# A change to a kernel

A Trainium2 kernel in raw Bass. Each change is traced through the code before it is run; then its result is given, and at the end why.

## The inputs

From the reference program:

~~~python
D_MODEL = 1024
BATCH = 1
SEQ = 256
DEPTH = 2
CHUNK = 64
N_A_LAYERS = DEPTH // 2
N_B_LAYERS = DEPTH - N_A_LAYERS
HEAD_DIM = 64
N_HEADS_A = D_MODEL // HEAD_DIM
N_HEADS_B = D_MODEL // HEAD_DIM
N_KV_HEADS_B = 4
GROUP_B = N_HEADS_B // N_KV_HEADS_B
WINDOW = 128
WINDOW_CHUNKS = WINDOW // CHUNK
Q_BLOCK = 128
D_FF = 2816
RMS_EPS = 1e-6
MACARON_WEIGHT = 0.5
N_NORMS = 6
kernel_name = "yoco_fox_swa_sink_macaron"
_drawn_inputs = setup_inputs
def setup_inputs(seed: int = 0) -> dict:
    key = jax.random.key(seed)
    ks = jax.random.split(key, 16)
    D, F = D_MODEL, D_FF
    hd_a = N_HEADS_A * HEAD_DIM
    hd_b = N_HEADS_B * HEAD_DIM
    kv_b = N_KV_HEADS_B * HEAD_DIM
    nrm = lambda k, shape, fan_in: jax.random.normal(k, shape, jnp.float32) * fan_in ** -0.5
    return {
        "x": jax.random.normal(ks[0], (BATCH, SEQ, D), jnp.float32),
        "ffn_w_gate": nrm(ks[1], (DEPTH, 2, D, F), D),
        "ffn_w_up": nrm(ks[2], (DEPTH, 2, D, F), D),
        "ffn_w_down": nrm(ks[3], (DEPTH, 2, F, D), F),
        "norm_g": 1.0 + 0.05 * jax.random.normal(ks[4], (DEPTH, N_NORMS, D), jnp.float32),
        "a_w_in": nrm(ks[5], (N_A_LAYERS, D, 3 * hd_a + N_HEADS_A), D),
        "a_b_f": jax.random.uniform(ks[6], (N_A_LAYERS, N_HEADS_A), jnp.float32, 1.0, 6.0),
        "a_w_o": nrm(ks[7], (N_A_LAYERS, hd_a, D), hd_a),
        "kv_norm_g": 1.0 + 0.05 * jax.random.normal(ks[8], (D,), jnp.float32),
        "b_w_kv": nrm(ks[9], (D, 2 * kv_b), D),
        "b_w_q": nrm(ks[10], (N_B_LAYERS, D, hd_b), D),
        "b_sinks": 0.5 * jax.random.normal(ks[11], (N_B_LAYERS, N_HEADS_B), jnp.float32),
        "b_w_o": nrm(ks[12], (N_B_LAYERS, hd_b, D), hd_b),
    }
def setup_inputs(seed=0):
    import zlib
    import numpy as np
    out = dict(_drawn_inputs(seed))
    spreads = {}
    factors = {}
    for name, (base, spread) in spreads.items():
        noise = np.random.default_rng([zlib.crc32(name.encode()), seed]).standard_normal(out[name].shape)
        drawn = base * np.exp(spread * noise) if base else spread * noise
        out[name] = __import__('jax').numpy.asarray(drawn.astype(out[name].dtype))
    for name, factor in factors.items():
        out[name] = (out[name] * factor).astype(out[name].dtype)
    return out
~~~

## The kernel

This version passes the check below. Parts that the changes do not touch are left out, as marked.

~~~python
from contextlib import ExitStack
import numpy as np
import concourse.bass as bass
from concourse import mybir
F32 = mybir.dt.float32
F32R = mybir.dt.float32r
ALU = mybir.AluOpType
ACT = mybir.ActivationFunctionType
AX = mybir.AxisListType
P = 128
NB = 2
D = 1024
DC = D // P
# ... lines 14 to 16 left out
DH = 64
H = D // DH
PAIRS = H // 2
KVH = 4
COLS = 512
RING = 3
DMAS = 2
EPS = 1e-6
SEG = 3 * P
MASKED = -1.0e38
FAR = 1.0e38
GAINS = 3
GU = (0, 1)
HT = 2
Y = 4
SC = (0, 1)
# ... lines 33 to 38 stand in the diff
    ident = np.eye(P)
    tri = k <= s
    diag = np.where(s <= k, 0.0, MASKED)
    causal = np.concatenate([diag, np.zeros((P, P)), diag], 1)
    q0, q1, keys = k, k + P, np.arange(2 * P)[None, :]
    def band(q, key):
        near = (key // 64 <= q // 64) & (key // 64 >= q // 64 - 1)
        return np.where(near, np.abs(q - key), FAR)
    dist = np.concatenate([band(q0, keys[:, :P]), band(q1, keys)], 1)
    return np.concatenate([ident, tri, np.ones((P, P)), causal, dist], 1).astype(np.float32)
def trunk(nc, x_in, w_gate, w_up, w_down, norm_g, a_w_in, a_b_f, a_w_o, kv_norm_g, b_w_kv, b_w_q,
          b_sinks, b_w_o, tables, out):
    ctx = ExitStack()
    with ctx:
# ... lines 53 to 56 left out
        w_raw = sb("w_raw", [P, RING, 4, COLS])
        w_hi = sb("w_hi", [P, RING, 4, COLS], F32R)
        w_lo = sb("w_lo", [P, RING, 4, COLS], F32R)
# ... lines 60 to 63 left out
        xt_hi = sb("xt_hi", [P, 2, DC, NB * P], F32R)
        xt_lo = sb("xt_lo", [P, 2, DC, NB * P], F32R)
        ht_hi = sb("ht_hi", [P, 2, NB * P], F32R)
        ht_lo = sb("ht_lo", [P, 2, NB * P], F32R)
        zeros = sb("zeros", [P, COLS], F32R)
        rows = sb("rows", [P, NB, COLS])
        silu = rows[:, 0, :].rearrange("p (t f) -> p t f", t=NB)
        hid = rows[:, 1, :].rearrange("p (t f) -> p t f", t=NB)
        v_rows = sb("v_rows", [P, NB, D])
        q_t = sb("q_t", [P, PAIRS, NB * P])
        k_t = sb("k_t", [P, PAIRS, NB * P])
# ... lines 75 to 103 left out
        ps = ctx.enter_context(nc.psum_tensor("ps", [P, 8, 512], F32))
        raw_landed = [sem(f"raw_landed{i}") for i in range(RING)]
        hi_ready, lo_ready, unit_used = sem("hi_ready"), sem("lo_ready"), sem("unit_used")
# ... lines 107 to 117 left out
        ht_hi_ready, ht_ready, y0_ready = sem("ht_hi_ready"), sem("ht_ready"), sem("y0_ready")
        f_raw, f_rows_ready, f_t_raw, fz_ready, fe_ready = (sem("f_raw"), sem("f_rows_ready"), sem("f_t_raw"),
                                                            sem("fz_ready"), sem("fe_ready"))
# ... lines 121 to 123 left out
        cb_raw, decay_ready, sc_raw, logits_done = (sem("cb_raw"), sem("decay_ready"), sem("sc_raw"),
                                                    sem("logits_done"))
        neg_mx_ready, exp_ready, probs_ready = sem("neg_mx_ready"), sem("exp_ready"), sem("probs_ready")
        pt_raw, pt_ready, ot_raw, ot_hi_ready, ot_ready = (sem("pt_raw"), sem("pt_ready"), sem("ot_raw"),
                                                           sem("ot_hi_ready"), sem("ot_ready"))
        N_FFN, N_FOX, N_KV, N_SWA = 3 * STEPS, 16, 2, 8
        U_FFN0 = 0
        U_FOX = U_FFN0 + N_FFN
        U_FFN1 = U_FOX + N_FOX
# ... lines 133 to 137 left out
        QK = [0, 4, 6, 10]
        V = [2, 8]
        F_OUT, S_OUT = 12, 4
        ROW_ORDER = ["qk0", "v0", "qk1", "qk2", "v1", "qk3", "kv", "q0", "q1"]
        TURN_ORDER = ["qk0", "qk1", "qk2", "qk3", "kv", "q0", "q1"]
        FFN_PREP = [0, 2, 4, 6]
        P_FOX, P_KV, P_SWA = 1, 3, 5
        VERSION = [0, 1, 2, 3, 3, 4, 5]
        GAIN_ROWS = [(0, 0), (0, 1), (0, 2), (0, 3), (0, 4), (0, 5), None, (1, 0), (1, 1), (1, 2), (1, 3), (1, 4),
                     (1, 5)]
        PRE = [0, 2, 4, 6, 7, 9, 11]
        POST = [1, 3, 5, 8, 10, 12]
        SUBLAYERS = len(POST)
# ... lines 151 to 156 stand in the diff
        @block.sync
        def _(sp):
            def load_gain(m):
                before = m - GAINS
                if before >= 0 and before in PRE:
                    sp.wait_ge(xg_ready, QS * (PRE.index(before) + 1))
                elif before >= 0:
                    sp.wait_ge(x_ready, NB * (POST.index(before) + 1))
                row = GAIN_ROWS[m]
                src = kv_norm_g if row is None else norm_g[row[0], row[1]]
                sp.dma_start(gains[:, m % GAINS, :], src.partition_broadcast(P)).then_inc(gain_landed[m % GAINS], 16)
            def load(u, pieces, i=0):
                if u >= RING or looped(i):
                    sp.wait_ge(lo_ready, u - RING + 1 + 3 * i)
                for dst, src in pieces:
                    sp.dma_start(dst, src).then_inc(raw_landed[u % RING], 16)
            def columns(u, w, cols, half):
                width = COLS // len(cols)
                load(u, [(w_raw[:, u % RING, :, n * width:(n + 1) * width],
                          w[half * 4 * P:(half + 1) * 4 * P, col:col + width].rearrange("(k p) n -> p k n", p=P))
                         for n, col in enumerate(cols)])
# ... lines 178 to 186 left out
            def ffn(f, next_gains):
# ... lines 188 to 190 left out
                gate_up(u + 2, l, j, 0, 1)
                gate_up(u + 3, l, j, 1, 1)
                down(u + 4, l, j, 0)
                for m in next_gains:
                    load_gain(m)
                with sp.Fori(1, STEPS - 1) as i:
                    gate_up(u + 2, l, j, 0, i + 1, i)
                    gate_up(u + 3, l, j, 1, i + 1, i)
                    down(u + 4, l, j, i, i)
# ... lines 200 to 206 stand in the diff
                    load_gain(0)
            ffn(0, [1, 2])
            fox_units = sorted([(QK[g], [g * 2 * P, D + g * 2 * P]) for g in range(4)]
                               + [(V[g], [2 * D + g * COLS, 2 * D + g * COLS + COLS // 2]) for g in range(2)])
            for u, cols in fox_units:
                for half in range(2):
                    columns(U_FOX + u + half, a_w_in[0], cols, half)
                if u == V[0]:
                    load_gain(3)
                    load_gain(4)
            output_projection(U_FOX + F_OUT, a_w_o[0])
            ffn(1, [5, 6, 7])
            for half in range(2):
                columns(U_KV + half, b_w_kv, [0, COLS // 2], half)
            ffn(2, [8, 9])
            for n in range(4):
                columns(U_SWA + n, b_w_q[0], [(n // 2) * COLS, (n // 2) * COLS + COLS // 2], n % 2)
            load_gain(10)
            load_gain(11)
            output_projection(U_SWA + S_OUT, b_w_o[0])
# ... lines 227 to 258 left out
        def _(act):
            act.dma_start(table[:, :], tables).then_inc(table_landed, 16)
            def split(u, i=0):
                act.wait_ge(raw_landed[u % RING], DMAS * 16 * (u // RING + 1) + DMAS * 16 * i)
                if u >= RING or looped(i):
                    act.wait_ge(unit_used, u - RING + 1 + 3 * i)
                nc.scalar.activation(w_hi[:, u % RING], w_raw[:, u % RING], ACT.Copy).then_inc(hi_ready, 1)
# ... lines 266 to 280 left out
            def xt_parts(k, t):
                for half in range(2):
                    n = 2 * t + half
                    act.wait_ge(xt_raw, QS * k + n + 1)
                    nc.scalar.activation(xt_hi[:, k % 2, 4 * half:4 * half + 4, t * P:(t + 1) * P],
                                         ps[:, n, :].rearrange("p (c t) -> p c t", t=P),
                                         ACT.Copy).then_inc(xt_hi_ready, 1)
            def boundary(b, last_unit, k):
                act.wait_ge(y0_ready, b + 1)
                square(ps[:, Y:Y + 2, :], ss_y[:, 0:1], sq_y_ready, NB * b + 1)
                if k is not None:
                    split(last_unit + 2)
                act.wait_ge(unit_used, last_unit + 1)
                square(ps[:, Y + 2:Y + 4, :], ss_y[:, 1:2], sq_y_ready, NB * b + 2)
# ... lines 295 to 298 left out
            def silu_step(f, u, n, i=0, first=False):
                for t in range(NB):
                    if t == 0:
                        act.wait_ge(gu0_ready, n + 1 + i)
                    else:
                        act.wait_ge(unit_used, u + 1 + 3 * i)
# ... lines 305 to 310 left out
            def ht_part(n, i=0):
                act.wait_ge(ht_raw, n + 1 + i)
                nc.scalar.activation(ht_hi[:, :, :], ps[:, HT, :].rearrange("p (c t) -> p c t", c=2),
                                     ACT.Copy).then_inc(ht_hi_ready, 1)
# ... lines 315 to 332 left out
            def rows_out(last_unit, dst, bank=ROWS[0]):
                act.wait_ge(unit_used, last_unit + 1)
                act.wait_ge(r_x_ready, NB * VERSION[P_FOX if last_unit < U_FFN1 else P_SWA] + NB)
                nc.scalar.activation(dst, ps[:, bank, :], ACT.Copy, scale=r_x[:, 0:1]).then_inc(rows_act, 1)
            def heads_out(name, dst, scale):
                act.wait_ge(rows_t, made(TURN_ORDER, name))
                nc.scalar.activation(dst, ps[:, ROWS[0], :].rearrange("p (c t) -> p c t", c=2), ACT.Copy,
                                     scale=scale).then_inc(heads_act, 1)
            def exps(pair):
                b, s, windowed = pair % 2, pair % 3, pair >= PAIRS
                act.wait_ge(neg_mx_ready, pair + 1)
                for j in range(2):
                    for t, cols in enumerate((slice(0, P), slice(P, SEG))):
                        last = nc.scalar.activation(probs[:, s, j, cols], probs[:, s, j, cols], ACT.Exp,
                                                    bias=neg_mx[:, b, j, t:t + 1], accum_out=sums[:, b, j, t:t + 1])
                if windowed:
                    last = nc.scalar.activation(sink_e[:, b], sink_d[:, b], ACT.Exp)
                last.then_inc(exp_ready, 1)
            def probs_t_out(pair):
                act.wait_ge(pt_raw, pair + 1)
                if pair >= 2:
                    act.wait_ge(ot_raw, pair - 1)
                for j in range(2):
                    last = nc.scalar.activation(probs_t[:, pair % 2, j, :], ps[:, PTB[j], 0:SEG], ACT.Copy)
# ... lines 357 to 364 stand in the diff
            xt_parts(0, 1)
            square_x(0)
            act.dma_start(wf_raw[:, :, :], a_w_in[0, :, 3 * D:3 * D + H].rearrange("(k p) h -> p k h", p=P))\
               .then_inc(small_landed, 16)
            act.dma_start(bf[:, :], a_b_f[0].partition_broadcast(P)).then_inc(small_landed, 16)
            act.dma_start(sinks[:, :], b_sinks[0].partition_broadcast(P)).then_inc(small_landed, 16)
            ffn(0)
            U = U_FOX
            act.wait_ge(small_landed, 48)
            act.wait_ge(zeros_ready, 3)
# ... lines 375 to 442 stand in the diff
            split(U_FFN2)
            act.wait_ge(unit_used, U_KV + 2)
            act.wait_ge(r_x_ready, NB * VERSION[P_KV] + NB)
            for twin in range(2):
                nc.scalar.activation(rows[:, 0, :].rearrange("p (h s d) -> p h s d", s=2, d=DH)[:, :, twin, :],
                                     ps[:, ROWS[0], 0:KVH * DH].rearrange("p (h d) -> p h d", d=DH), ACT.Copy,
                                     scale=r_x[:, 0:1])
            nc.scalar.activation(v_rows[:, 0, 0:KVH * DH], ps[:, ROWS[0], KVH * DH:COLS], ACT.Copy,
                                 scale=r_x[:, 0:1]).then_inc(rows_act, 1)
            split(U_FFN2 + 1)
            xt_parts(4, 0)
            xt_parts(4, 1)
            heads_out("kv", k_t[:, 0:2, :], 1.0)
            ffn(2)
            U = U_SWA
# ... lines 458 to 479 stand in the diff
            boundary(5, U_FFN3 + N_FFN - 1, None)
        @block.vector
        def _(dve):
            steps = [0]
            def chained(ins):
                steps[0] += 1
                ins.then_inc(dve_step, 1)
                dve.wait_ge(dve_step, steps[0])
            def split(u, i=0):
                dve.wait_ge(hi_ready, u + 1 + 3 * i)
                nc.vector.tensor_tensor(w_lo[:, u % RING], w_raw[:, u % RING], w_hi[:, u % RING].bitcast(F32),
                                        ALU.subtract).then_inc(lo_ready, 1)
            def gain(m, half):
                dve.wait_ge(gain_landed[m % GAINS], 16 * (m // GAINS + 1))
                return gains[:, m % GAINS, half * COLS:(half + 1) * COLS]
            def pregain(k, t, half):
                cols = slice(half * COLS, (half + 1) * COLS)
                nc.vector.tensor_tensor(xg[:, t, cols], x[:, t, cols], gain(PRE[k], half), ALU.mult)\
                  .then_inc(xg_ready, 1)
            def post(b, k, t):
                dve.wait_ge(r_y_ready, NB * b + t + 1)
                for half in range(2):
                    cols = slice(half * COLS, (half + 1) * COLS)
                    chained(nc.vector.scalar_tensor_tensor(
                        out=xg[:, t, cols], in0=ps[:, Y + 2 * t + half, :], scalar=r_y[:, t:t + 1],
# ... lines 505 to 513 left out
            def xt_parts(k, t):
                for half in range(2):
# ... lines 516 to 518 left out
                    nc.vector.tensor_tensor(xt_lo[cols], ps[:, n, :].rearrange("p (c t) -> p c t", t=P),
                                            xt_hi[cols].bitcast(F32), ALU.subtract).then_inc(xt_ready, 1)
# ... lines 521 to 556 left out
            def rows_out(last_unit, dst, bank=ROWS[1]):
                dve.wait_ge(unit_used, last_unit + 1)
                dve.wait_ge(r_x_ready, NB * VERSION[P_FOX if last_unit < U_FFN1 else P_SWA] + NB)
                nc.vector.tensor_scalar(dst, ps[:, bank, :], r_x[:, 1:2], None, ALU.mult).then_inc(rows_dve, 1)
            def heads_out(name, dst, scale):
                dve.wait_ge(rows_t, made(TURN_ORDER, name))
                nc.vector.tensor_scalar(dst, ps[:, ROWS[1], :].rearrange("p (c t) -> p c t", c=2), scale, None,
                                        ALU.mult).then_inc(heads_dve, 1)
            def logits(pair):
                p, b, s, windowed = pair % PAIRS, pair % 2, pair % 3, pair >= PAIRS
                if not windowed:
                    dve.wait_ge(cb_raw, p + 1)
                    spread = ps[:, CB, :].rearrange("p (h s) -> p h s", h=2)
# ... lines 570 to 574 left out
                    last.then_inc(decay_ready, 1)
                    dve.wait_ge(decay_ready, p + 1)
# ... lines 577 to 579 left out
                for j in range(2):
                    h = 2 * p + j
                    if windowed:
                        slope = float(np.float32(2.0) ** np.float32(-8.0 * (h + 1) / H))
                        last = nc.vector.scalar_tensor_tensor(out=probs[:, s, j, :], in0=dist, scalar=-slope,
                                                              in1=ps[:, SC[j], 0:SEG], op0=ALU.mult, op1=ALU.add)
                    else:
                        for t, cols in enumerate((slice(0, P), slice(P, SEG))):
                            last = nc.vector.scalar_tensor_tensor(
                                out=probs[:, s, j, cols], in0=ps[:, SC[j], cols], scalar=c_tok[:, t, h:h + 1],
                                in1=decay[:, j, cols], op0=ALU.add, op1=ALU.add)
                last.then_inc(logits_done, 1)
                dve.wait_ge(logits_done, pair + 1)
# ... lines 593 to 599 left out
            def normalise(pair):
                b, s = pair % 2, pair % 3
                dve.wait_ge(exp_ready, pair + 1)
                if pair >= PAIRS:
                    chained(nc.vector.tensor_tensor(sums[:, b], sums[:, b], sink_e[:, b], ALU.add))
                chained(nc.vector.reciprocal(recip[:, b], sums[:, b]))
                for j in range(2):
                    for t, cols in enumerate((slice(0, P), slice(P, SEG))):
                        last = nc.vector.tensor_scalar(probs[:, s, j, cols], probs[:, s, j, cols],
                                                       recip[:, b, j, t:t + 1], None, ALU.mult)
# ... lines 610 to 617 stand in the diff
                    pregain(0, t, half)
                split(t)
                xt_parts(0, t)
            ffn(0)
            U = U_FOX
            dve.wait_ge(wf_hi_ready, 1)
            nc.vector.tensor_tensor(wf_lo[:, :, 0:H], wf_raw[:, :, :], wf_hi[:, :, 0:H].bitcast(F32),
# ... lines 625 to 631 stand in the diff
                last = nc.vector.scalar_tensor_tensor(out=fz[:, 0, t, :], in0=f_tok[:, t, :], scalar=r_x[:, t:t + 1],
                                                      in1=bf[:, :], op0=ALU.mult, op1=ALU.add)
            chained(last)
# ... lines 635 to 694 stand in the diff
            split(U_FFN2)
            for t in range(NB):
                dve.wait_ge(xt_raw, QS * P_KV + 2 * t + 2)
                for half in range(2):
                    pregain(4, t, half)
            dve.wait_ge(unit_used, U_KV + 2)
            dve.wait_ge(r_x_ready, NB * VERSION[P_KV] + NB)
            for twin in range(2):
                nc.vector.tensor_scalar(rows[:, 1, :].rearrange("p (h s d) -> p h s d", s=2, d=DH)[:, :, twin, :],
                                        ps[:, ROWS[1], 0:KVH * DH].rearrange("p (h d) -> p h d", d=DH), r_x[:, 1:2],
                                        None, ALU.mult)
            nc.vector.tensor_scalar(v_rows[:, 1, 0:KVH * DH], ps[:, ROWS[1], KVH * DH:COLS], r_x[:, 1:2], None,
                                    ALU.mult).then_inc(rows_dve, 1)
            split(U_FFN2 + 1)
            xt_parts(4, 0)
            xt_parts(4, 1)
            heads_out("kv", k_t[:, 2:4, :], 1.0)
            ffn(2)
            U = U_SWA
# ... lines 714 to 735 stand in the diff
            post(5, None, 0)
            post(5, None, 1)
        @block.tensor
        def _(pe):
            def transpose_x(k, t):
                for half in range(2):
                    pe.wait_ge(xg_ready, QS * k + 2 * t + half + 1)
                    for c in range(4):
# ... lines 744 to 752 stand in the diff
                    nc.tensor.matmul(ps[:, bank, :], xt_hi[left], w_lo[:, slot, k, :], start=False, stop=False)
                    last = nc.tensor.matmul(ps[:, bank, :], xt_lo[left], w_hi[:, slot, k, :], start=False, stop=stop)
                return last
            def unit(u, parity, half, banks, block0_done=None, i=0):
                pe.wait_ge(lo_ready, u + 1 + 3 * i)
                last = half_unit(u, 0, parity, half, banks[0])
                if block0_done is not None:
                    last.then_inc(block0_done, 1)
                half_unit(u, 1, parity, half, banks[1]).then_inc(unit_used, 1)
            def first_units(k, u, parity, banks, block0_done=None):
                for t in range(NB):
                    transpose_x(k, t)
                    for half in range(2):
                        pe.wait_ge(xt_ready, QS * k + 2 * t + half + 1)
                        pe.wait_ge(lo_ready, u + half + 1)
                        last = half_unit(u + half, t, parity, half, banks[t])
                        if t == 1:
                            last.then_inc(unit_used, 1)
                    if t == 0 and block0_done is not None:
                        last.then_inc(block0_done, 1)
            def clear_y():
                for bank in range(Y, Y + 4):
                    nc.tensor.matmul(ps[:, bank, :], zeros[:, 0:P], zeros[:, :], start=True, stop=False,
# ... lines 776 to 783 left out
            def down_part(u, t, c, stop=False):
                slot, tokens = u % RING, slice(t * P, (t + 1) * P)
                for left, w in ((ht_hi, w_hi), (ht_hi, w_lo), (ht_lo, w_hi)):
                    for half in range(2):
                        last = nc.tensor.matmul(ps[:, Y + 2 * t + half, :], left[:, c, tokens],
# ... lines 789 to 791 left out
            def down(u, n, i=0):
                pe.wait_ge(ht_ready, n + 1 + i)
                pe.wait_ge(lo_ready, u + 1 + 3 * i)
# ... lines 795 to 797 left out
                last.then_inc(unit_used, 1)
            def ffn(f, meanwhile=None):
# ... lines 800 to 804 left out
                with pe.Fori(0, STEPS - 2) as i:
                    transpose_h(n, i)
                    unit(u + 2, 0, 0, GU, i=i)
                    unit(u + 3, 0, 1, GU, block0_done=gu0_ready, i=i)
# ... lines 809 to 811 left out
                unit(u + 29, 0, 0, GU)
                unit(u + 30, 0, 1, GU, block0_done=gu0_ready)
                pe.wait_ge(ht_ready, n + 1)
                pe.wait_ge(lo_ready, u + 32)
                ht_free = [down_part(u + 31, 0, 0), down_part(u + 31, 0, 1), down_part(u + 31, 1, 0),
                           down_part(u + 31, 1, 1)]
                ht_free[-1].then_inc(unit_used, 1)
                transpose_h(n + 1)
                pe.wait_ge(ht_ready, n + 2)
                pe.wait_ge(lo_ready, u + 33)
                down_part(u + 32, 0, 0)
                down_part(u + 32, 0, 1, stop=True).then_inc(y0_ready, 1)
                down_part(u + 32, 1, 0)
                down_part(u + 32, 1, 1, stop=True).then_inc(unit_used, 1)
            def project(u, banks=ROWS, halves=(0, 1)):
                for half in halves:
                    unit(u + half, 1, half, banks)
            def rows_done(name):
                pe.wait_ge(rows_act, made(ROW_ORDER, name))
                pe.wait_ge(rows_dve, made(ROW_ORDER, name))
            def heads_done(name):
                pe.wait_ge(heads_act, made(TURN_ORDER, name))
                pe.wait_ge(heads_dve, made(TURN_ORDER, name))
            def turn(name):
                rows_done(name)
                for c in range(4):
                    for t in range(NB):
                        at = ((c % 2) * 2 + t) * P
                        last = nc.tensor.transpose(ps[:, ROWS[c // 2], at:at + P], rows[:, t, c * P:(c + 1) * P],
                                                   ident)
                last.then_inc(rows_t, 1)
            def forget_gates():
                pe.wait_ge(wf_ready, 1)
                for c in range(DC):
                    for left, right in ((wf_hi, xt_hi), (wf_hi, xt_lo), (wf_lo, xt_hi)):
                        last = nc.tensor.matmul(ps[:, 0, 0:NB * P], left[:, c, :], right[:, P_FOX % 2, c, :],
                                                start=c == 0 and left is wf_hi and right is xt_hi,
# ... lines 849 to 864 left out
            def scores(pair):
                p, windowed = pair % PAIRS, pair >= PAIRS
                if not windowed:
                    if p:
                        pe.wait_ge(decay_ready, p)
                    for j in range(2):
                        h = 2 * p + j
                        last = nc.tensor.matmul(ps[:, CB, j * NB * P:(j + 1) * NB * P],
                                                ident[0:H, h:h + 1].to_broadcast([H, P]), c_t[:, :], start=True,
                                                stop=True)
                    last.then_inc(cb_raw, 1)
                if pair:
                    pe.wait_ge(logits_done, pair)
                for j in range(2):
                    heads = slice(j * DH, (j + 1) * DH)
                    keys = k_t[heads, p // 2 if windowed else p, :]
                    nc.tensor.matmul(ps[:, SC[j], 0:P], q_t[heads, p, 0:P], keys[:, 0:P], start=True, stop=True)
                    last = nc.tensor.matmul(ps[:, SC[j], P:SEG], q_t[heads, p, P:NB * P], keys, start=True, stop=True)
                last.then_inc(sc_raw, 1)
            def transpose_probs(pair):
                pe.wait_ge(probs_ready, pair + 1)
                if pair:
                    pe.wait_ge(pt_ready, pair)
                for j in range(2):
                    for n in range(3):
                        last = nc.tensor.transpose(ps[:, PTB[j], n * P:(n + 1) * P],
                                                   probs[:, pair % 3, j, n * P:(n + 1) * P], ident)
                last.then_inc(pt_raw, 1)
            def values(pair):
                p = pair % PAIRS
# ... lines 895 to 973 stand in the diff
                turn("kv")
                heads_done("kv")
# ... lines 976 to 998 stand in the diff
_OUTS = [((1, NB * P, D), "float32")]
def kernel(**inputs):
    import numpy as _np
    import concourse.bacc as _bacc
    from concourse import mybir as _mybir
    from concourse.bass_utils import run_bass_kernel_spmd as _run
    nc = _bacc.Bacc("TRN2", target_bir_lowering=False, num_devices=1)
    arrays, args = {}, []
# ... lines 1007 to 1016 left out
~~~

## The check

Each version is built for the chip and then run in the instruction-level simulator with its race detector on. The run must end, and the outputs must be finite and agree with the reference within bounds. A version can fail by a data race, a semaphore race, a deadlock, NaN or inf, wrong values, a read of memory that it has not written, or a refusal by the build. The simulator fills memory that was never written with NaN and refuses most reads of bytes that still belong to an earlier tile.

## Change 1, to the kernel above

~~~diff
--- before.py
+++ after.py
@@ -33,6 +33,8 @@
 PTB = (2, 3)
 OT = 4
 CB = 6
+V0_BANKS = (2, 3)
+Q1_BANKS = (6, 7)
 ROWS = (5, 7)
 def constants():
     k, s = np.arange(P)[:, None], np.arange(P)[None, :]
@@ -151,6 +153,9 @@
         QS = 2 * NB
         def made(order, name):
             return order.index(name) + 1
+        def ot_bank(pair):
+            last = pair % PAIRS - (PAIRS - 2)
+            return OT if last < 0 else SC[last]
         def looped(i):
             return not isinstance(i, int)
         block = ctx.enter_context(nc.Block())
@@ -200,7 +205,8 @@
                 down(u + 32, l, j, STEPS - 1)
             def output_projection(u, w):
                 for n in range(4):
-                    columns(u + n, w, [COLS * (1 - n // 2), COLS * (1 - n // 2) + COLS // 2], n % 2)
+                    col = COLS * (1 - n % 2)
+                    columns(u + n, w, [col, col + COLS // 2], n // 2)
             for t in range(NB):
                 sp.dma_start(x[:, t, :], x_in[0, t * P:(t + 1) * P, :]).then_inc(x_landed[t], 16)
                 if t == 0:
@@ -357,8 +363,12 @@
                 last.then_inc(pt_ready, 1)
             def ot_part(pair):
                 act.wait_ge(ot_raw, pair + 1)
-                nc.scalar.activation(xt_hi[:, 0, pair % PAIRS, :], ps[:, OT, 0:NB * P], ACT.Copy)\
+                nc.scalar.activation(xt_hi[:, 0, pair % PAIRS, :], ps[:, ot_bank(pair), 0:NB * P], ACT.Copy)\
                   .then_inc(ot_hi_ready, 1)
+            def qk_rows_out(g):
+                rows_out(U_FOX + QK[g] + 1, rows[:, 0, :])
+            def q_out(g):
+                heads_out(f"qk{g}", q_t[:, 2 * g:2 * g + 2, :], DH ** -0.5)
             split(0)
             xt_parts(0, 0)
             split(1)
@@ -375,68 +385,64 @@
             nc.scalar.activation(wf_hi[:, :, 0:H], wf_raw[:, :, :], ACT.Copy).then_inc(wf_hi_ready, 1)
             boundary(0, U - 1, P_FOX)
             split(U + 2)
-            rows_out(U + QK[0] + 1, rows[:, 0, :])
+            qk_rows_out(0)
+            split(U + 3)
             act.wait_ge(f_raw, 1)
             nc.scalar.activation(f_rows[:, :], ps[0:H, 0, 0:NB * P], ACT.Copy).then_inc(f_rows_ready, 1)
-            split(U + 3)
+            q_out(0)
+            split(U + 4)
             act.wait_ge(fz_ready, 1)
             nc.scalar.activation(fz[:, 2], fz[:, 1], ACT.Exp).then_inc(act_step, 1)
             act.wait_ge(act_step, 1)
             nc.scalar.activation(fz[:, 3], fz[:, 2], ACT.Ln, bias=1.0).then_inc(fe_ready, 1)
-            split(U + 4)
-            rows_out(U + V[0] + 1, v_rows[:, 0, 0:COLS], bank=OT)
+            split(U + 5)
             act.wait_ge(c_raw, 1)
             nc.scalar.activation(c_t[:, :], ps[0:H, 1, 0:NB * P], ACT.Copy)
             nc.scalar.activation(c_tok[:, :, :], ps[:, 1, NB * P:NB * P + NB * H].rearrange("p (t h) -> p t h", h=H),
                                  ACT.Copy).then_inc(c_ready, 1)
-            split(U + 5)
-            def qk_rows_out(g):
-                rows_out(U_FOX + QK[g] + 1, rows[:, 0, :])
-            def q_out(g):
-                heads_out(f"qk{g}", q_t[:, 2 * g:2 * g + 2, :], DH ** -0.5)
-            q_out(0)
+            rows_out(U + V[0] + 1, v_rows[:, 0, 0:COLS], bank=V0_BANKS[0])
             split(U + 6)
             exps(0)
+            probs_t_out(0)
+            exps(1)
             split(U + 7)
             qk_rows_out(1)
+            ot_part(0)
+            q_out(1)
+            probs_t_out(1)
             split(U + 8)
-            probs_t_out(0)
-            q_out(1)
-            exps(1)
-            split(U + 9)
-            ot_part(0)
-            probs_t_out(1)
             exps(2)
-            split(U + 10)
-            qk_rows_out(2)
             ot_part(1)
             probs_t_out(2)
+            exps(3)
+            split(U + 9)
+            qk_rows_out(2)
+            ot_part(2)
             q_out(2)
-            exps(3)
+            probs_t_out(3)
+            split(U + 10)
+            exps(4)
+            ot_part(3)
+            probs_t_out(4)
             split(U + 11)
             rows_out(U + V[1] + 1, v_rows[:, 0, COLS:D])
             split(U + 12)
-            ot_part(2)
-            probs_t_out(3)
-            exps(4)
+            exps(5)
+            ot_part(4)
+            probs_t_out(5)
             split(U + 13)
             qk_rows_out(3)
-            ot_part(3)
-            probs_t_out(4)
+            ot_part(5)
             q_out(3)
-            exps(5)
             split(U + 14)
-            ot_part(4)
-            probs_t_out(5)
             exps(6)
-            ot_part(5)
             exps(7)
             probs_t_out(6)
+            split(U + 15)
             ot_part(6)
             probs_t_out(7)
+            split(U + 16)
             ot_part(7)
-            split(U + 15)
-            split(U + 16)
             boundary(1, U_FFN1 - 1, 2)
             ffn(1)
             boundary(2, U_KV - 1, P_KV)
@@ -458,22 +464,24 @@
             boundary(3, U - 1, P_SWA)
             split(U + 2)
             rows_out(U + 1, rows[:, 0, :])
+            split(U + 3)
             heads_out("q0", q_t[:, 0:2, :], DH ** -0.5)
-            split(U + 3)
             split(U + 4)
             exps(PAIRS)
-            split(U + 5)
             exps(PAIRS + 1)
-            rows_out(U + 3, rows[:, 0, :])
             for pair in range(PAIRS, 2 * PAIRS):
                 probs_t_out(pair)
+                if pair == PAIRS + 1:
+                    split(U + 5)
+                    rows_out(U + 3, rows[:, 0, :], bank=Q1_BANKS[0])
+                ot_part(pair)
                 if pair + 2 < 2 * PAIRS:
                     exps(pair + 2)
-                ot_part(pair)
-                if pair == PAIRS:
+                if pair == PAIRS + 1:
                     heads_out("q1", q_t[:, 4:6, :], DH ** -0.5)
                     split(U + 6)
-            split(U + 7)
+                if pair == 2 * PAIRS - 2:
+                    split(U + 7)
             split(U + 8)
             boundary(4, U_FFN3 - 1, 6)
             ffn(3)
@@ -610,8 +618,12 @@
                 last.then_inc(probs_ready, 1)
             def ot_part(pair):
                 dve.wait_ge(ot_hi_ready, pair + 1)
-                nc.vector.tensor_tensor(xt_lo[:, 0, pair % PAIRS, :], ps[:, OT, 0:NB * P],
+                nc.vector.tensor_tensor(xt_lo[:, 0, pair % PAIRS, :], ps[:, ot_bank(pair), 0:NB * P],
                                         xt_hi[:, 0, pair % PAIRS, :].bitcast(F32), ALU.subtract).then_inc(ot_ready, 1)
+            def qk_rows_out(g):
+                rows_out(U_FOX + QK[g] + 1, rows[:, 1, :])
+            def k_out(g):
+                heads_out(f"qk{g}", k_t[:, 2 * g:2 * g + 2, :], 1.0)
             for t in range(NB):
                 dve.wait_ge(x_landed[t], 16)
                 for half in range(2):
@@ -625,7 +637,9 @@
                                     ALU.subtract).then_inc(wf_ready, 1)
             boundary(0, U - 1, P_FOX)
             split(U + 2)
-            rows_out(U + QK[0] + 1, rows[:, 1, :])
+            qk_rows_out(0)
+            split(U + 3)
+            k_out(0)
             dve.wait_ge(f_t_raw, 1)
             f_tok = ps[:, 1, 0:NB * H].rearrange("p (t h) -> p t h", h=H)
             for t in range(NB):
@@ -635,60 +649,53 @@
             chained(nc.vector.scalar_tensor_tensor(out=fz[:, 1], in0=fz[:, 0], scalar=-1.0, in1=fz[:, 0],
                                                    op0=ALU.mult, op1=ALU.min))
             nc.vector.tensor_scalar(fz[:, 0], fz[:, 0], 0.0, None, ALU.min).then_inc(fz_ready, 1)
-            dve.wait_ge(fz_ready, 1)
-            split(U + 3)
+            split(U + 4)
             dve.wait_ge(fe_ready, 1)
             nc.vector.tensor_tensor(logf[:, :, :], fz[:, 0], fz[:, 3], ALU.subtract).then_inc(logf_ready, 1)
-            split(U + 4)
-            rows_out(U + V[0] + 1, v_rows[:, 1, 0:COLS], bank=CB)
             split(U + 5)
-            def qk_rows_out(g):
-                rows_out(U_FOX + QK[g] + 1, rows[:, 1, :])
-            def k_out(g):
-                heads_out(f"qk{g}", k_t[:, 2 * g:2 * g + 2, :], 1.0)
-            k_out(0)
+            rows_out(U + V[0] + 1, v_rows[:, 1, 0:COLS], bank=V0_BANKS[1])
             split(U + 6)
             logits(0)
+            normalise(0)
+            logits(1)
             split(U + 7)
-            normalise(0)
+            normalise(1)
             qk_rows_out(1)
+            ot_part(0)
+            k_out(1)
             split(U + 8)
-            k_out(1)
-            logits(1)
-            normalise(1)
-            split(U + 9)
-            ot_part(0)
             logits(2)
-            split(U + 10)
-            qk_rows_out(2)
             normalise(2)
             ot_part(1)
+            logits(3)
+            split(U + 9)
+            normalise(3)
+            qk_rows_out(2)
+            ot_part(2)
             k_out(2)
-            logits(3)
+            split(U + 10)
+            logits(4)
+            normalise(4)
+            ot_part(3)
             split(U + 11)
-            normalise(3)
             rows_out(U + V[1] + 1, v_rows[:, 1, COLS:D])
             split(U + 12)
-            ot_part(2)
-            logits(4)
-            split(U + 13)
-            normalise(4)
-            qk_rows_out(3)
-            ot_part(3)
-            k_out(3)
             logits(5)
-            split(U + 14)
             normalise(5)
             ot_part(4)
+            split(U + 13)
+            qk_rows_out(3)
+            ot_part(5)
+            k_out(3)
             logits(6)
+            split(U + 14)
             normalise(6)
-            ot_part(5)
             logits(7)
             normalise(7)
+            split(U + 15)
             ot_part(6)
+            split(U + 16)
             ot_part(7)
-            split(U + 15)
-            split(U + 16)
             boundary(1, U_FFN1 - 1, 2)
             ffn(1)
             boundary(2, U_KV - 1, P_KV)
@@ -714,22 +721,27 @@
             boundary(3, U - 1, P_SWA)
             split(U + 2)
             rows_out(U + 1, rows[:, 1, :])
+            split(U + 3)
             heads_out("q0", q_t[:, 2:4, :], DH ** -0.5)
-            split(U + 3)
+            logits(PAIRS)
             split(U + 4)
-            logits(PAIRS)
-            split(U + 5)
+            normalise(PAIRS)
             logits(PAIRS + 1)
-            rows_out(U + 3, rows[:, 1, :])
             for pair in range(PAIRS, 2 * PAIRS):
-                normalise(pair)
+                if pair + 1 < 2 * PAIRS:
+                    normalise(pair + 1)
+                if pair == PAIRS + 1:
+                    split(U + 5)
+                    rows_out(U + 3, rows[:, 1, :], bank=Q1_BANKS[1])
                 if pair + 2 < 2 * PAIRS:
                     logits(pair + 2)
                 ot_part(pair)
-                if pair == PAIRS:
+                if pair == PAIRS + 1:
                     heads_out("q1", q_t[:, 6:8, :], DH ** -0.5)
+                if pair == PAIRS + 2:
                     split(U + 6)
-            split(U + 7)
+                if pair == 2 * PAIRS - 2:
+                    split(U + 7)
             split(U + 8)
             boundary(4, U_FFN3 - 1, 6)
             ffn(3)
@@ -744,9 +756,9 @@
                         last = nc.tensor.transpose(ps[:, 2 * t + half, c * P:(c + 1) * P],
                                                    xg[:, t, (4 * half + c) * P:(4 * half + c + 1) * P], ident)
                     last.then_inc(xt_raw, 1)
-            def half_unit(u, t, parity, half, bank):
+            def half_unit(u, t, parity, half, bank, chunks=range(4)):
                 slot = u % RING
-                for k in range(4):
+                for k in chunks:
                     left = (slice(None), parity, 4 * half + k, slice(t * P, (t + 1) * P))
                     start, stop = half == 0 and k == 0, half == 1 and k == 3
                     nc.tensor.matmul(ps[:, bank, :], xt_hi[left], w_hi[:, slot, k, :], start=start, stop=False)
@@ -895,79 +907,87 @@
                 pe.wait_ge(pt_ready, pair + 1)
                 if pair:
                     pe.wait_ge(ot_ready, pair)
+                if ot_bank(pair) != OT:
+                    pe.wait_ge(logits_done, pair - p + PAIRS)
                 for j in range(2):
                     h = (2 * p + j) // 4 if pair >= PAIRS else 2 * p + j
                     v = v_rows[:, :, h * DH:(h + 1) * DH]
-                    o = ps[j * DH:(j + 1) * DH, OT, 0:NB * P]
+                    o = ps[j * DH:(j + 1) * DH, ot_bank(pair), 0:NB * P]
                     pt = probs_t[:, pair % 2, j, :]
                     nc.tensor.matmul(o, v[:, 0, :], pt[:, 0:2 * P], start=True, stop=False)
                     last = nc.tensor.matmul(o[:, P:2 * P], v[:, 1, :], pt[:, 2 * P:SEG], start=False, stop=True)
                 last.then_inc(ot_raw, 1)
-            def output_early(u, pairs_done):
-                pe.wait_ge(ot_ready, pairs_done)
-                unit(u, 0, 0, (Y + 1, Y + 3))
+            def out_part(u, n, t, pairs_done, chunks=range(4)):
+                pe.wait_ge(lo_ready, u + n + 1)
+                last = PAIRS - 2 if n == 1 and t == 0 else 4 * (n // 2) + chunks[-1] + 1
+                pe.wait_ge(ot_ready, pairs_done + last)
+                return half_unit(u + n, t, 0, n // 2, Y + 2 * t + 1 - n % 2, chunks)
             def output_rest(u, pairs_done):
-                pe.wait_ge(ot_ready, pairs_done)
-                unit(u + 1, 0, 1, (Y + 1, Y + 3))
-                pe.wait_ge(lo_ready, u + 4)
-                for t in range(NB):
-                    for half in range(2):
-                        last = half_unit(u + 2 + half, t, 0, half, Y + 2 * t)
-                        if t == 1:
-                            last.then_inc(unit_used, 1)
-                    if t == 0:
-                        last.then_inc(y0_ready, 1)
+                out_part(u, 2, 0, pairs_done, range(3))
+                values(pairs_done + PAIRS - 1)
+                out_part(u, 3, 0, pairs_done, range(3))
+                out_part(u, 2, 0, pairs_done, range(3, 4))
+                out_part(u, 3, 0, pairs_done, range(3, 4)).then_inc(y0_ready, 1)
+                out_part(u, 2, 1, pairs_done).then_inc(unit_used, 1)
+                out_part(u, 3, 1, pairs_done).then_inc(unit_used, 1)
             pe.wait_ge(table_landed, 16)
             pe.wait_ge(zeros_ready, 3)
             ffn(0)
             U = U_FOX
             first_units(P_FOX, U + QK[0], 1, ROWS)
             forget_gates()
+            turn("qk0")
             forget_tokens()
-            project(U + V[0], banks=(OT, CB))
+            unit(U + V[0], 1, 0, V0_BANKS)
             forget_sums()
-            turn("qk0")
+            unit(U + V[0] + 1, 1, 1, V0_BANKS)
             pe.wait_ge(c_ready, 1)
-            rows_done("v0")
             heads_done("qk0")
             scores(0)
-            project(U + QK[1])
+            unit(U + QK[1], 1, 0, ROWS)
+            scores(1)
+            rows_done("v0")
             transpose_probs(0)
+            unit(U + QK[1] + 1, 1, 1, ROWS)
+            values(0)
             turn("qk1")
-            scores(1)
+            transpose_probs(1)
             heads_done("qk1")
-            project(U + QK[2], halves=(0,))
-            values(0)
-            transpose_probs(1)
             scores(2)
-            project(U + QK[2], halves=(1,))
+            unit(U + QK[2], 1, 0, ROWS)
             values(1)
+            scores(3)
             transpose_probs(2)
+            unit(U + QK[2] + 1, 1, 1, ROWS)
+            values(2)
             turn("qk2")
-            scores(3)
+            transpose_probs(3)
             heads_done("qk2")
-            project(U + V[1])
-            values(2)
-            transpose_probs(3)
             scores(4)
-            rows_done("v1")
-            project(U + QK[3])
+            unit(U + V[1], 1, 0, ROWS)
             values(3)
             transpose_probs(4)
-            turn("qk3")
+            unit(U + V[1] + 1, 1, 1, ROWS)
             scores(5)
-            heads_done("qk3")
+            rows_done("v1")
+            unit(U + QK[3], 1, 0, ROWS)
             values(4)
             transpose_probs(5)
+            unit(U + QK[3] + 1, 1, 1, ROWS)
+            values(5)
+            turn("qk3")
+            out_part(U + F_OUT, 1, 0, 0)
+            heads_done("qk3")
             scores(6)
-            output_early(U + F_OUT, 4)
-            values(5)
+            out_part(U + F_OUT, 0, 0, 0)
             scores(7)
+            out_part(U + F_OUT, 0, 1, 0).then_inc(unit_used, 1)
             transpose_probs(6)
+            pe.wait_ge(decay_ready, PAIRS)
+            out_part(U + F_OUT, 1, 1, 0).then_inc(unit_used, 1)
             values(6)
             transpose_probs(7)
-            values(7)
-            output_rest(U + F_OUT, PAIRS)
+            output_rest(U + F_OUT, 0)
             ffn(1)
             first_units(P_KV, U_KV, 1, ROWS)
             def turn_keys():
@@ -976,23 +996,35 @@
             ffn(2, meanwhile=turn_keys)
             U = U_SWA
             first_units(P_SWA, U, 1, ROWS)
+            pe.wait_ge(lo_ready, U + 3)
+            half_unit(U + 2, 0, 1, 0, Q1_BANKS[0])
             turn("q0")
             heads_done("q0")
             scores(PAIRS)
-            project(U + 2, halves=(0,))
+            half_unit(U + 2, 1, 1, 0, Q1_BANKS[1]).then_inc(unit_used, 1)
             scores(PAIRS + 1)
-            project(U + 2, halves=(1,))
+            pe.wait_ge(lo_ready, U + 4)
+            half_unit(U + 3, 0, 1, 1, Q1_BANKS[0])
             for pair in range(PAIRS, 2 * PAIRS):
-                if pair == 2 * PAIRS - 2:
-                    output_early(U + S_OUT, PAIRS + 4)
                 transpose_probs(pair)
                 if pair + 2 < 2 * PAIRS:
                     scores(pair + 2)
+                if pair == 2 * PAIRS - 3:
+                    out_part(U + S_OUT, 0, 1, PAIRS).then_inc(unit_used, 1)
+                elif pair == 2 * PAIRS - 2:
+                    out_part(U + S_OUT, 1, 1, PAIRS)
+                elif pair == 2 * PAIRS - 1:
+                    out_part(U + S_OUT, 1, 0, PAIRS).then_inc(unit_used, 1)
+                    break
                 values(pair)
                 if pair == PAIRS:
+                    half_unit(U + 3, 1, 1, 1, Q1_BANKS[1]).then_inc(unit_used, 1)
+                elif pair == PAIRS + 1:
                     turn("q1")
                     heads_done("q1")
-            output_rest(U + S_OUT, 2 * PAIRS)
+                elif pair == 2 * PAIRS - 4:
+                    out_part(U + S_OUT, 0, 0, PAIRS)
+            output_rest(U + S_OUT, PAIRS)
             ffn(3)
 _INS = ["x", "ffn_w_gate", "ffn_w_up", "ffn_w_down", "norm_g", "a_w_in", "a_b_f", "a_w_o", "kv_norm_g", "b_w_kv",
         "b_w_q", "b_sinks", "b_w_o"]
~~~

### Trace

1. The diff, in order.
 - Constants: `V0_BANKS = (2, 3)`, `Q1_BANKS = (6, 7)`; `ot_bank(pair)` gives bank 4 for p = 0..5, bank 0 for p = 6, bank 1 for p = 7.
 - `output_projection`: units n = 0..3 are now (columns 1-n%2, row half n//2).
 - ACT: `ot_part` reads `ot_bank`; Fox and SWA orders change; v0 moves from bank 4 to 2 and q1 from 5 to 6.
 - DVE: mirrored; v0 comes from bank 3; `dve.wait_ge(fz_ready, 1)` is removed.
 - PE: `half_unit` gains `chunks`; `values` gains a `logits_done` wait; `out_part` and a new `output_rest` replace the early/rest pair; both schedules are rewritten.

2. Output projection arithmetic. `out_part` writes bank `Y + 2*t + 1 - n % 2`. For n=0 it is 5 (t=0) and 7 (t=1), with columns from 512. For n=1 it is 4 and 6, with columns from 0. n=2 and n=3 repeat those banks with row half 1. `start` needs half 0 and k 0, `stop` needs half 1 and k 3, so each bank gets one start and 24 matmuls. The split into `range(3)` and `range(3, 4)` covers k 0..3 once. Interleaved groups sit in different banks, and the Trainium skill's PSUM page clears bits only in the written bank, so neither group loses its sum. The values agree.

3. Are the inputs there? With `chunks[-1]`=3 and n//2=0, `ot_ready` must reach 4; with n//2=1 and range(3) it must reach 7, and with k=3 it must reach 8. Chunk 4*half+k is pair 4*half+k. The special case n=1, t=0 asks 6, because bank 4 must also be free of pair 5's read. In SWA, 8 is added. This closes.

4. Pairs 6 and 7 in banks 0 and 1: can DVE still be reading scores there? `pe.wait_ge(logits_done, pair - p + PAIRS)` gives 8 for Fox and 16 for SWA, so every score read has finished. `ot_part` readers finish before `ot_ready` 8, which PE needs before the next transposes to banks 0..3.

5. v0 in banks 2 and 3. The earlier x transposes of t=1 used them, and `first_units` waits on `xt_ready`, counted after the DVE read. The next writer is `transpose_probs(0)`, after `rows_done("v0")` (2 on both counters: qk0, v0). Bank 6 no longer holds v0 when `scores(0)` writes it, so that order is free.

6. Removed `fz_ready` wait: does DVE read its own `fz[:, 0]` too soon? ACT waits `fz_ready` 1 before the Exp, and the Ln increments `fe_ready`; DVE waits `fe_ready` 1 before the subtract. The completion reaches DVE through ACT.

7. Fox start, for deadlock. PE: qk0, gates, `turn("qk0")` (both `qk_rows_out(0)` come early), tokens, unit U+2, sums, unit U+3. ACT `split(U+3)` needs `unit_used` U+1, `split(U+4)` U+2, `split(U+5)` U+3. The last is met by unit U+2, which precedes the sums, so ACT reaches `c_raw`. DVE issues `k_out(0)` before `f_t_raw`, matching PE's turn before tokens. `split(U+6)` needs U+4, and unit U+3 gives it before `c_ready` is awaited.

8. Fox pairs 0 to 2. `scores(1)` waits `logits_done` 1 and `decay_ready` 1 from `logits(0)`, behind `split(U+6)`. `transpose_probs(0)` waits `normalise(0)`. ACT runs `exps(0)`, `probs_t_out(0)`, `exps(1)`; `logits(1)` has scores issued before that transpose. `values(0)` precedes `turn("qk1")`, as `ot_part(0)` precedes `q_out(1)`. `scores(3)` waits `logits_done` 3; `logits(2)` follows `split(U+8)`, which needs `unit_used` U+6, met by unit U+5. No cycle.

9. Fox middle and end. `values(3)` uses heads 6 and 7, columns up to 512, in v0. `values(4)` follows `rows_done("v1")`. `split(U+13)` needs U+11 and is met by unit U+10, before `values(5)`. `out_part(…,1,0)` needs lo U+14 and `ot_ready` 6; DVE does `ot_part(5)` before `k_out(3)`, so neither waits on the PE's later `scores(6)`. Banks 5 and 7 are written after `heads_done("qk3")`. Bank 6 is the shared decay bank: `out_part(…,1,1)` follows `decay_ready` 8, incremented by DVE before that wait can pass.

10. Fox tail. `unit_used` reaches U+13 after n=0, t=1 and U+14 after n=1, t=1; both blocks of each unit precede their increment. `split(U+15)` needs U+13 and `split(U+16)` needs U+14, so neither slot (12 or 13) is overwritten early. `output_rest` first asks lo U+15 and `ot_ready` 7; ACT does `split(U+15)` then `ot_part(6)`, whose `ot_raw` 7 comes from `values(6)`. `values(7)` then needs `pt_ready` 8 from `probs_t_out(7)`, which follows. The later pieces need lo U+16 and `ot_ready` 8. The tail ends at `unit_used` U+16.

11. SWA start. Bank 6 gets unit U+2, t=0 before `turn("q0")`: the turn writes 5 and 7 only, and t=1 normalisation had read bank 6 before its x transposes. Bank 7 gets t=1 after `heads_done("q0")`. U+3 finishes bank 6 with half 1, bank 7 after `values(8)`. `rows_out(U + 3…)` needs `unit_used` U+4, and `turn("q1")` waits for both row copies before overwriting bank 7.

12. SWA loop. Pair 9: PE issues `values(9)`, then the turn; ACT does `probs_t_out(9)`, `split(U+5)` (needs U+3), rows, `ot_part(9)`, `exps(11)`; DVE does `normalise(10)`, rows, `logits(11)`. Scores 11 precede `values(9)`, so these progress. Pair 12 uses lo U+5 and `ot_ready` 12. Pair 13 counts U+5, letting `split(U+7)` run in pair 14. Pair 14 writes bank 6, whose q1 rows were copied. Pair 15 asks `ot_ready` 14 before bank 4, counts U+6, then `output_rest` handles `values(15)`. `split(U+8)` needs U+6. Last count is U+8.

13. Buffers by pair. `logits(q)` always follows `normalise(q-2)`, so `neg_mx` and `sums` slots are free. Probs slot q%3: scores(q) follows transpose q-3 on PE in every case (q=5 after 4, q=10 after 8), and DVE consumes those scores; the exact wait lines 577 to 579 are left out. `probs_t` reuse keeps its `ot_raw` wait. `rows` is rewritten only after each engine's `heads_out` saw the previous `rows_t`.

14. Forecast: no fault stands. The riskiest new access is the pair 6 and 7 output in the score banks, closed by `pe.wait_ge(logits_done, pair - p + PAIRS)`; next is bank 6 of the projection, closed by `pe.wait_ge(decay_ready, PAIRS)`. The residual risk lies in left-out lines and a missed ordering in a long schedule. The version should pass.

Verdict before the run: it passes the check (chance of passing: 88 in 100).

### Result

The version passed the check.

## Why change 1 passed

A near version failed with a data race:

~~~text
PsumBankConflict: PSUM bank conflict (core 0): PE WRITE(ps) and the earlier Activation READ(ps) both use PSUM bank 4, partitions 0-31, and nothing orders them: the earlier instruction is Activation instruction #155 and engine PE is only synchronized with Activation instructions through #154.
Prior Instruction I-785 : ACT Activation wait:S[ot_raw]>=6 out=[dt.float32r@xt_hi_set+1280:[[4096, 128], [1, 256]]] in=[dt.float32@ps_set+2048:[[4096, 128], [1, 256]], 0, 1, 0] func=ActivationFunctionType.Copy  update:S[ot_hi_ready]++1
[cut]
~~~

From that version to this one:

~~~diff
--- before.py
+++ after.py
@@ -920,5 +920,6 @@
             def out_part(u, n, t, pairs_done, chunks=range(4)):
                 pe.wait_ge(lo_ready, u + n + 1)
-                pe.wait_ge(ot_ready, pairs_done + 4 * (n // 2) + chunks[-1] + 1)
+                last = PAIRS - 2 if n == 1 and t == 0 else 4 * (n // 2) + chunks[-1] + 1
+                pe.wait_ge(ot_ready, pairs_done + last)
                 return half_unit(u + n, t, 0, n // 2, Y + 2 * t + 1 - n % 2, chunks)
             def output_rest(u, pairs_done):
~~~

The easiest place to break was bank 4. `OT = 4` holds the outputs of pairs 0 to 5, and `Y + 2*t + 1 - n % 2` gives bank 4 for n=1, t=0. Fox issues `out_part(U + F_OUT, 1, 0, 0)` soon after `values(5)`, with only `turn("qk3")` between.

By its operands the projection needs pairs 0 to 3, so the near version waited for `ot_ready` 4. `values(5)` itself waits for 5, which covers pair 4 only. ACT's copy of pair 5 was unordered. The message shows that copy: `S[ot_raw]>=6`, `xt_hi_set+1280` (5 × 256), `ps_set+2048` (bank 4). PE was synchronized through ACT #154, likely `qk_rows_out(3)`, and the copy is #155. The PE writer is likely the first matmul of this `out_part`; the message does not name the call.

The passing line asks for `PAIRS - 2` = 6. DVE increments `ot_ready` for pair 5 after its own bank 4 read, and that read waits for `ot_hi_ready` 6, so both readers are finished. In SWA `values(14)` already waits for 14, covering pair 13.

The rule comes from the message and the Trainium skill's PSUM page: two engines on one bank and quadrant need an order. Pairs 6 and 7 avoid bank 4 through `ot_bank`, guarded by the `logits_done` wait.

On a chip. No chip run of this version is shown, and a pass in the simulator leaves that open.

The trace in hindsight. The forecast was right. Step 3 decided it: it read the special case as asking 6 because bank 4 must be free of pair 5's read, which is the hazard the near version ran into. Step 14 ranked the score banks and bank 6 above bank 4, the one place a run shows broken. Step 11's earlier bank 6 readers and step 13's exact wait in lines 577 to 579 rested on left-out lines; the pass settles them for the simulator only. The same holds for the long deadlock traces in steps 7 to 12.

To carry over. When a projection's output bank was lately another product's bank, check its wait against the last reader of that bank on each engine as well as against its own operands. Here four pairs sufficed as data but six were needed to free bank 4.
